# A change to a kernel

A Trainium2 kernel in raw Bass. Each change is traced through the code before it is run; then its result is given, and at the end why.

## The inputs

From the reference program:

~~~python
D_MODEL = 1024
BATCH = 1
SEQ = 256
DEPTH = 2
DEC_BATCH = 8
DEC_SEQ = 8
PAST_LEN = 1024
PAGE_SIZE = 128
N_META = 16
N_HEADS = 16
N_KV_HEADS = 2
HEAD_DIM = D_MODEL // N_HEADS
GROUP = N_HEADS // N_KV_HEADS
ATT_W = N_HEADS * HEAD_DIM
KV_W = N_KV_HEADS * HEAD_DIM
WINDOW = 128
BLOCK = 128
ATT_SCALE = HEAD_DIM ** -0.5
REC_W = 5 * D_MODEL // 4
REC_BLOCKS = 16
REC_BW = REC_W // REC_BLOCKS
CONV_W = 4
LRU_C = 8.0
D_FF = 3 * D_MODEL
N_EXPERTS = 8
TOP_K = 2
EXPERT_FF = 3 * D_MODEL // 2
N_DENSE = (DEPTH + 1) // 2
N_MOE = DEPTH // 2
IN_SIZES = (ATT_W, KV_W, KV_W, REC_W, REC_W, D_MODEL, D_MODEL)
IN_W = sum(IN_SIZES)
RMS_EPS = 1e-6
kernel_name = 'hybrid_swa_sink_rglru_moe_step'
~~~

The reference program's inputs, by name, type and shape:

~~~text
x_prompt: float32 [1, 256, 1024]
x_sample: float32 [8, 8, 1024]
cache_k: float32 [2, 8, 128, 2, 64]
cache_v: float32 [2, 8, 128, 2, 64]
state_conv: float32 [2, 8, 3, 1280]
state_rglru: float32 [2, 8, 1280]
meta_tokens: float32 [16, 1024]
ln_mix: float32 [2, 1024]
w_in: float32 [2, 1024, 5888]
attn_sinks: float32 [2, 16]
w_conv: float32 [2, 4, 1280]
b_conv: float32 [2, 1280]
w_rg_a: float32 [2, 16, 80, 80]
b_rg_a: float32 [2, 1280]
w_rg_i: float32 [2, 16, 80, 80]
b_rg_i: float32 [2, 1280]
rg_lambda: float32 [2, 1280]
w_att_proj: float32 [2, 1024, 1024]
w_rec_proj: float32 [2, 1280, 1024]
w_out: float32 [2, 1024, 1024]
ln_ffn: float32 [2, 1024]
w_ffn_gate: float32 [1, 1024, 3072]
w_ffn_up: float32 [1, 1024, 3072]
w_ffn_down: float32 [1, 3072, 1024]
w_router: float32 [1, 1024, 8]
b_router: float32 [1, 8]
w_exp_gate: float32 [1, 8, 1024, 1536]
w_exp_up: float32 [1, 8, 1024, 1536]
w_exp_down: float32 [1, 8, 1536, 1024]
ln_final: float32 [1024]
~~~

## The kernel

This version passes the check below. Parts that the changes do not touch are left out, as marked.

~~~python
from contextlib import ExitStack
import numpy as np
import concourse.bass as bass
from concourse import mybir
F32 = mybir.dt.float32
F32R = mybir.dt.float32r
I32 = mybir.dt.int32
U32 = mybir.dt.uint32
ALU = mybir.AluOpType
ACT = mybir.ActivationFunctionType
AX = mybir.AxisListType.X
P = 128
D = 1024
KD = D // P
META, SEQ, SB, SS = 16, 256, 8, 8
TP = META + SEQ
TS = SB * SS
T = TP + TS
WIN = 128
HD = 64
REC = 1280
KR = REC // P
CW = 4
EP = CW - 1 + SS
EXT = CW - 1 + TP + SB * EP
C = EXT - (CW - 1)
FF = 3072
KF = FF // P
EFF = 1536
NE = 8
SLOTS = 128
EPS = 1e-6
BASE_ADDR = 16512
NT, TR = 3, T // 3
CH = 8 * P
N_IN = 46
N_G, N_A, N_R, N_O = 8, 8, 10, 8
N_Q, N_MG = 20, 16
C_I, N_I = N_Q - 2, N_MG + 2
N_U = 12
C_G = N_Q + N_MG
C_Y = C_G + N_G
C_A = C_Y + KR
C_R = C_A + N_A
C_O = C_R + N_R
K1 = 6
SCANS = {0: (4, 5), 2: (6, 7), 3: (8, 9)}
REC_STEPS = {2: (0, 1, 2), 3: (3, 4), 4: (5, 6), 5: (7, 8), 6: (9,)}
N_MIX = N_IN + N_G + N_A + N_R + N_O
N_FFN = 3 * KF
N_EXP = 36
# ... lines 52 to 58 stand in the diff
SC_BANK = [0, 1, 4, 5, 6, 7, 2, 3]
TOK_BANK = [2, 3, 4, 5, 6, 2]
DUMP = T
ATT_UNITS = [("A", 0), ("A", 1), ("A", 2), ("B", 0), ("B", 1), ("A", 3)] + [("B", u) for u in range(2, 8)] +\
    [("C", 0)] + [("D", u) for u in range(4)]
NU = len(ATT_UNITS)
ATT_W = {"A": 128, "B": 256, "C": 144, "D": 136}
ATT_N = {"A": 4, "B": 2, "C": 2, "D": 2}
SINK0 = {"A": 0, "B": 16, "C": 32, "D": 34}
CONST_SIZES = [("ident", 128), ("ones", 128), ("mA", 256), ("mB", 256), ("mC", 144), ("mD", 136),
               ("tri", 128), ("iota", 128), ("rank", 24), ("valid", 24)]
PAR_SIZES = [("ln_mix", 8), ("ln_ffn", 8), ("w_conv", 40), ("b_conv", 10), ("b_a", 10), ("b_i", 10),
             ("lam", 10), ("sinks", 36)]
def offsets(sizes):
    out, at = {}, 0
    for name, n in sizes:
        out[name] = (at, at + n)
        at += n
    return out, at
CONST, N_CONST = offsets(CONST_SIZES)
PAR, N_PAR = offsets(PAR_SIZES)
GATE_IN = [[0, 1], [0, 1, 2], [1, 2, 3], [2, 3, 4], [3, 4]]
STATE_IN = KR * (SB * 3 + SB)
STATE_OUT = KR * (3 + SB * 3 + 1 + SB)
def build_step(nc, w_mix, w_ffn, w_moe, x_in, consts_in, par_in, misc_in, state_in, kc_in, vc_in,
               o_y, o_kp, o_vp, o_ks, o_vs, o_state):
    with ExitStack() as ctx:
        slab = ctx.enter_context(nc.sbuf_tensor("slab", [P, 212800 // 4], F32))
        base = BASE_ADDR
        used = {}
        def at(name, shape, dt, off):
            n = int(np.prod(shape[1:])) * 4
            assert off + n <= 212800, (name, off + n)
            used[name] = (off, off + n)
            return nc.alloc_sbuf_tensor_at(name, shape, dt, offset=base + off)
        x = at("x", [P, KD, T], F32, 0)
        raw = at("raw", [P, RING, CH], F32, 10752)
        whi = [at(f"whi{i}", [P, 8, P], F32R, 27136 + 8192 * i) for i in range(SPLIT)]
        wlo = [at(f"wlo{i}", [P, 8, P], F32R, 31232 + 8192 * i) for i in range(SPLIT)]
        xnh = at("xnh", [P, KD, T], F32R, 43520)
        xnl = at("xnl", [P, KD, T], F32R, 54272)
        atth = at("atth", [P, KD, T], F32R, 156736)
        attl = at("attl", [P, KD, T], F32R, 65024)
        qkx = at("qkx", [P, 20, T], F32, 65024)
        gates = at("gates", [P, 16, T], F32, 92864)
        yr = at("yr", [P, KR, T], F32, 114368)
        R_, E_, XC_, I_ = 127808, 142208, 156736, 171136
        rg = at("rg", [P, KR, C], F32, R_)
        ext = at("ext", [P, KR, EXT], F32, E_)
        xc = at("xc", [P, KR, C], F32, XC_)
        ig = at("ig", [P, KR, C], F32, I_)
        xch = at("xch", [P, KR, C], F32R, 78464)
        xcl = at("xcl", [P, KR, C], F32R, E_)
        vnew = at("vnew", [SS, SB, P], F32, I_)
        sp = [at(f"sp{i}", [P, 512], F32, I_ + 4096 + 2048 * i) for i in range(2)]
        pt = [at(f"pt{i}", [P, 4, P], F32, I_ + 8192 + 2048 * i) for i in range(2)]
        asq = at("asq", [P, KR, C], F32, E_)
        mul = at("mul", [P, KR, C], F32, 78464)
        hs = at("hs", [P, KR, C], F32, E_)
        rect = at("rect", [P, KR, T], F32, I_)
        rech = at("rech", [P, KR, T], F32R, R_)
        recl = at("recl", [P, KR, T], F32R, 78464)
        mgh = at("mgh", [P, KD, T], F32R, 43520)
        mgl = at("mgl", [P, KD, T], F32R, XC_)
        sq = at("sq", [P, KD, T], F32, I_)
        nt = at("nt", [P, KD, T], F32, E_)
        rms = at("rms", [P, T], F32, E_ + 10752)
        rstd = at("rstd", [P, T], F32, I_ + 12096)
        xuh = at("xuh", [P, KD, T], F32R, 129536)
        xul = at("xul", [P, KD, T], F32R, I_)
        ssq = [at(f"ssq{i}", [P, T], F32, XC_ + 10752 + 1344 * i) for i in range(2)]
        acc = at("acc", [P, T], F32, I_ + 10752)
        ssq0 = at("ssq0", [P, KD, T], F32, 92864)
        hfh = at("hfh", [P, KF, T], F32R, 65024)
        hfl = at("hfl", [P, KF, T], F32R, 97280)
        sg = [at(f"sg{i}", [P, T], F32, XC_ + 1344 * i) for i in range(2)]
# ... lines 135 to 141 stand in the diff
        xe = [at(f"xe{i}", [P, D], F32, 10752 + 4096 * i) for i in range(2)]
        xeh = [at(f"xeh{i}", [P, KD, SLOTS], F32R, 18944 + 8192 * i) for i in range(2)]
        xel = [at(f"xel{i}", [P, KD, SLOTS], F32R, 23040 + 8192 * i) for i in range(2)]
        esg = at("esg", [P, 512], F32, 35328)
        eh = at("eh", [P, 512], F32, 37376)
        hth = [at(f"hth{i}", [P, 4, SLOTS], F32R, 39424 + 4096 * i) for i in range(2)]
        htl = [at(f"htl{i}", [P, 4, SLOTS], F32R, 41472 + 4096 * i) for i in range(2)]
        ys = at("ys", [P, D], F32, 47616)
        yeh = at("yeh", [P, D], F32R, 47616)
        yel = at("yel", [P, D], F32R, 14848)
        selt = at("selt", [P, T], F32R, 51712)
        lgt = at("lgt", [P, T], F32, XC_ + 10752)
        xg = [at(f"xg{i}", [P, T], F32, 152576 + 1344 * i) for i in range(2)]
# ... lines 155 to 162 stand in the diff
        kc = at("kc", [P, SB, WIN + SS], F32, o); o += 4352
        vc = at("vc", [P, SB, P], F32, o); o += 4096
        vp = at("vp", [P, 3, P], F32, o); o += 1536
        cst = at("cst", [P, N_CONST], F32, o); o += (N_CONST * 4 + 31) // 32 * 32
        par = at("par", [P, 2, N_PAR], F32, o); o += (2 * N_PAR * 4 + 31) // 32 * 32
# ... lines 168 to 174 stand in the diff
            o += (n * 4 + 31) // 32 * 32
            return t
        c1 = small("c1", 20); c2 = small("c2", 20); cm = small("cm", 20)
        sp_e = small("sp_e", 20); sp_z = small("sp_z", 20); sp_p = small("sp_p", 20); sp_q = small("sp_q", 20)
        nsink = small("nsink", 72)
        eps = small("eps", 1)
        mx = [small(f"mx{i}", 4) for i in range(2)]
        neg = [small(f"neg{i}", 4) for i in range(2)]
        dsk = [small(f"dsk{i}", 4) for i in range(2)]
        esk = [small(f"esk{i}", 4) for i in range(2)]
        rsum = [small(f"rsum{i}", 4) for i in range(2)]
        rinv = [small(f"rinv{i}", 4) for i in range(2)]
        lg = small("lg", 24); lg2 = small("lg2", 24); eq = small("eq", 24); oh1 = small("oh1", 24)
        oh2 = small("oh2", 24); top1 = small("top1", 3); top2 = small("top2", 3); rk = small("rk", 3)
        dlt = small("dlt", 3); e2 = small("e2", 3); w1 = small("w1", 3); w2 = small("w2", 3)
        msk = small("msk", 24, F32R); cwt = small("cwt", 24); pm = small("pm", 24)
        rr = small("rr", 24 * NR, F32R)
        scales = small("scales", 2 * NE); cnt = small("cnt", 1); c_a = small("c_a", 1)
        nit = small("nit", 3, I32); idx = small("idx", NE, U32)
        wr9 = small("wr9", KD * 9); e9 = small("e9", 9)
        trir = small("trir", P, F32R); onesr = small("onesr", P, F32R); zero = small("zero", P)
        dump = small("dump", 1); tokoff = small("tokoff", NT)
        rms3 = small("rms3", NT); rt3 = small("rt3", NT)
        ps = [ctx.enter_context(nc.psum_tensor(f"ps{i}", [P, 512], F32)) for i in range(8)]
        def sem(name):
            return ctx.enter_context(nc.semaphore(name))
        consts_loaded, par_loaded = sem("consts_loaded"), sem("par_loaded")
        x_loaded = [sem(f"x_loaded{i}") for i in range(4)]
        raw_loaded = [sem(f"raw_loaded{i}") for i in range(RING)]
        mraw_loaded = [sem(f"mraw_loaded{i}") for i in range(MRING)]
        hi_done, lo_done, pe_chunk = sem("hi_done"), sem("lo_done"), sem("pe_chunk")
        mhi_done, mlo_done, mpe_chunk = sem("mhi_done"), sem("mlo_done"), sem("mpe_chunk")
        sq_done, acc_done, sumsq_done, rms_done = sem("sq_done"), sem("acc_done"), sem("sumsq_done"), sem("rms_done")
        xu_hi, xu_lo = sem("xu_hi"), sem("xu_lo")
        nt_done, xhi_done, xlo_done = sem("nt_done"), sem("xhi_done"), sem("xlo_done")
        x_added, z_evac = sem("x_added"), sem("z_evac")
        ext_history, ext_ready, conv_saved, xc_split = sem("ext_history"), sem("ext_ready"), sem("conv_saved"), sem("xc_split")
        gate_evac = sem("gate_evac")
        kcache_loaded, vcache_loaded, state_loaded = sem("kcache_loaded"), sem("vcache_loaded"), sem("state_loaded")
        qt_ready = sem("qt_ready")
        k_ready, vt_mm, v_ready = sem("k_ready"), sem("vt_mm"), sem("v_ready")
        yr_ready, gates_ready = sem("yr_ready"), sem("gates_ready")
        s_mm, s_neg, p_exp, p_norm = sem("s_mm"), sem("s_neg"), sem("p_exp"), sem("p_norm")
        pt_mm, pt_copied, pv_mm, o_evac = sem("pt_mm"), sem("pt_copied"), sem("pv_mm"), sem("o_evac")
        xc_used, att_hi, att_lo = sem("xc_used"), sem("att_hi"), sem("att_lo")
        ap_post, rp_post, mg_split = sem("ap_post"), sem("rp_post"), sem("mg_split")
        lru_pair, m2_done, m_sqrt = sem("lru_pair"), sem("m2_done"), sem("m_sqrt")
        h_saved, scan_done = sem("h_saved"), sem("scan_done")
        rec_ready, rec_hi, rec_split = sem("rec_ready"), sem("rec_hi"), sem("rec_split")
        ffn_g, ffn_u, ffn_silu = sem("ffn_g"), sem("ffn_u"), sem("ffn_silu")
        ffn_h, ffn_hi, ffn_lo = sem("ffn_h"), sem("ffn_hi"), sem("ffn_lo")
        act_step, dve_step = sem("act_step"), sem("dve_step")
# ... lines 227 to 233 left out
        router_mm, logits_t, logits_mm = sem("router_mm"), sem("logits_t"), sem("logits_mm")
# ... lines 235 to 241 left out
        m_silu, m_h, t_mm, ht_hi, ht_lo = sem("m_silu"), sem("m_h"), sem("t_mm"), sem("ht_hi"), sem("ht_lo")
        ye_done, scattered, ysum_loaded, ysum_mm = sem("ye_done"), sem("scattered"), sem("ysum_loaded"), sem("ysum_mm")
        st_mm, st_evac, y_half, round_added = sem("st_mm"), sem("st_evac"), sem("y_half"), sem("round_added")
        ye_hi, ye_lo, sc_mm, m_add = sem("ye_hi"), sem("ye_lo"), sem("sc_mm"), sem("m_add")
        out_done, kv_out_done, state_out_done = sem("out_done"), sem("kv_out_done"), sem("state_out_done")
        def const(name):
            a, b = CONST[name]
            return cst[:, a:b]
        ident, ones = const("ident"), const("ones")
        def p_(l, name):
            a, b = PAR[name]
            return par[:, l, a:b]
        lnf, wrt, brt = misc[:, 0:8], misc[:, 8:72], misc[:, 72:96]
        def seqs(t):
            end = t.shape[2]
            return t[:, :, end - SB * EP:end].rearrange("p k (b e) -> p k b e", e=EP)
        def gain(n):
            return lnf if n == 4 else p_(n // 2, "ln_ffn" if n % 2 else "ln_mix")
        def att_part(u):
            kind, i = ATT_UNITS[u]
            o = ps[7]
            if kind == "A":
                return qkx[:, 2 * i:2 * i + 2, 0:P], o[:, 0:256].rearrange("p (k n) -> p k n", k=2)
            if kind == "B":
                return qkx[:, i, P:2 * P], o[:, 0:P]
            first = 2 * P if kind == "C" else TP + 16 * i
            return qkx[:, 0:KD, first:first + 16], o[:, 0:P].rearrange("p (h s) -> p h s", h=KD)
        block = ctx.enter_context(nc.Block())
        @block.sync
        def _(sy):
            sy.dma_start(raw[:, 0, :], w_mix[0, 0]).then_inc(raw_loaded[0], 16)
            sy.dma_start(par[:, :, :], par_in).then_inc(par_loaded, 16)
            for q in range(4):
                sy.dma_start(x[:, 2 * q:2 * q + 2, :], x_in[:, 2 * q:2 * q + 2, :]).then_inc(x_loaded[q], 16)
            sy.dma_start(raw[:, 1, :], w_mix[0, 1]).then_inc(raw_loaded[1], 16)
            sy.dma_start(cst[:, 0:256], consts_in[:, 0:256]).then_inc(consts_loaded, 16)
            def stream(src, c0, n):
                first = 0
                if c0 == 0:
                    for j in range(2, RING):
                        sy.dma_start(raw[:, j, :], src[j]).then_inc(raw_loaded[j], 16)
                    first = RING
                    sy.dma_start(cst[:, 256:N_CONST], consts_in[:, 256:N_CONST]).then_inc(masks_loaded, 16)
                    sy.dma_start(misc[:, :], misc_in).then_inc(masks_loaded, 16)
                with sy.Fori(first // 4, n // 4) as i:
                    for j in range(4):
                        sy.wait_ge(lo_done, i * 4 + (c0 + j + 1 - RING))
                        sy.dma_start(raw[:, (c0 + j) % RING, :], src[i * 4 + j]).then_inc(raw_loaded[(c0 + j) % RING], 16)
            stream(w_mix[0], 0, N_MIX)
            stream(w_ffn, N_MIX, N_FFN)
            stream(w_mix[1], BASE[1], N_MIX)
            sy.wait_ge(pe_chunk, BASE[1] + C_O)
            sy.wait_ge(mg_split, 2 * KD)
# ... lines 295 to 302 stand in the diff
            n_turns = sy.value_load(nit[0:1, 1:2], min_val=N_MOE // MRING - 1, max_val=3 * N_MOE // MRING - 1)
            with sy.Fori(0, n_turns) as i:
                for j in range(MRING):
                    sy.wait_ge(mpe_chunk, i * MRING + (j + 1))
                    sy.dma_start(mraw[j][:, :], w_moe[(i + 1) % (N_MOE // MRING) * MRING + j]).then_inc(mraw_loaded[j], 16)
            for j in range(LEAD):
                sy.wait_ge(mpe_chunk, n_turns * MRING + (j + 1))
                sy.dma_start(mraw[j][:, :], w_moe[j]).then_inc(mraw_loaded[j], 16)
            for k in range(KD):
                sy.wait_ge(nt_done, 2 * KD + k + 1)
                sy.dma_start(o_y[:, k, :], nt[:, k, :]).then_inc(out_done, 16)
            sy.wait_ge(out_done, 16 * KD)
        @block.gpsimd
        def _(pool):
            def add_squares(n):
                def squares(k):
                    return ssq0[:, k, :] if n == 0 else ssq[k % 2][:, :]
                for k in range(1, KD):
                    pool.wait_ge(sq_done, KD * n + k + 1)
                    if k > 1:
                        pool.wait_ge(acc_done, (KD - 1) * n + k - 1)
                    pool.tensor_tensor(acc[:, :], squares(0) if k == 1 else acc[:, :], squares(k), ALU.add).then_inc(acc_done, 1)
            for l in range(2):
                z0 = N_IN * l
                if l == 0:
                    pool.wait_ge(x_loaded[3], 16)
                else:
                    pool.wait_ge(kv_out_done, 16 * 5)
                    pool.wait_ge(pv_mm, NU)
                pool.dma_start(kc[:, :, 0:WIN], kc_in[l]).then_inc(kcache_loaded, 16)
                pool.dma_start(vc[:, :, :], vc_in[l]).then_inc(vcache_loaded, 16)
                pool.dma_start(stin[:, :], state_in[l]).then_inc(state_loaded, 16)
                if l == 0:
                    add_squares(0)
                else:
                    add_squares(2)
                pool.wait_ge(xlo_done, KD * (l + 1))
                pool.wait_ge(state_loaded, 16 * (l + 1))
                pool.memset(ext[:, :, 0:3], 0.0).then_inc(ext_history, 1)
                pool.tensor_copy(seqs(ext)[:, :, :, 0:3], stin[:, 0:240].rearrange("p (k b j) -> p k b j", k=KR, b=SB))\
                    .then_inc(ext_history, 1)
                pool.wait_ge(z_evac, z0 + 1)
                pool.wait_ge(kcache_loaded, 16 * (l + 1))
                pool.tensor_copy(kc[:, :, WIN:WIN + SS], qkx[:, 8, TP:T].rearrange("p (b s) -> p b s", b=SB))\
                    .then_inc(k_ready, 1)
                if l == 1:
                    pool.wait_ge(state_out_done, 16)
                pool.wait_ge(ext_ready, 2 * (l + 1))
                pool.tensor_copy(stout[:, 0:30].rearrange("p (k j) -> p k j", k=KR), ext[:, :, TP:TP + 3])\
                    .then_inc(conv_saved, 1)
                pool.tensor_copy(stout[:, 30:270].rearrange("p (k b j) -> p k b j", k=KR, b=SB), seqs(ext)[:, :, :, SS:EP])\
                    .then_inc(conv_saved, 1)
                pool.wait_ge(k_ready, l + 1)
                pool.wait_ge(z_evac, z0 + 2)
                pool.dma_start(o_kp[l], qkx[:, 8, TP - WIN:TP]).then_inc(kv_out_done, 16)
                pool.dma_start(o_vp[l], qkx[:, 9, TP - WIN:TP]).then_inc(kv_out_done, 16)
# ... lines 359 to 367 left out
                for t in range(KR):
# ... lines 369 to 371 left out
                    pool.tensor_tensor(rect[:, t, 0:TP], hs[:, t, 0:TP], yr[:, t, 0:TP], ALU.mult)
                    pool.tensor_tensor(rect[:, t, TP:T].rearrange("p (b s) -> p b s", b=SB), seqs(hs)[:, t, :, 3:EP],
                                       yr[:, t, TP:T].rearrange("p (b s) -> p b s", b=SB), ALU.mult).then_inc(rec_ready, 1)
                pool.tensor_copy(stout[:, 270:280].rearrange("p (k j) -> p k j", k=KR), hs[:, :, TP - 1:TP])\
# ... lines 376 to 391 left out
            pool.dma_start(tok_d[DUMP:DUMP + SLOTS, :].rearrange("p (a f) -> p a f", f=P), zeros).then_inc(tok_written, 16)
            for half, copied in ((0, tok_a), (1, tok_b)):
                for t in range(NT):
# ... lines 395 to 399 left out
            def idle(n):
                pool.tensor_tensor(spare[:, n:n + 1], zero[:, 0:1], zero[:, 0:1], ALU.add).then_inc(pool_passed, 1)
            def gather(e, r):
# ... lines 403 to 405 left out
                pool.wait_ge(tok_written, 16 * (2 * NT + 1))
# ... lines 407 to 410 left out
            with pool.Fori(0, n_rounds) as r:
                for e in range(NE):
                    gather(e + 1, r)
                    if e == 0:
                        for t in range(NT):
                            pool.dma_start(ysum_d[TR * t:TR * t + TR, :].rearrange("p (a f) -> p a f", f=P),
                                           zeros[0:TR]).then_inc(zero_done, 16)
                        pool.dma_start(ysum_d[DUMP:DUMP + SLOTS, :].rearrange("p (a f) -> p a f", f=P), zeros).then_inc(zero_done, 16)
                    if e < NE - 1:
                        if e == 0:
                            pool.wait_ge(zero_done, r * (16 * (NT + 1)) + 16 * (NT + 1))
# ... lines 422 to 428 left out
                    if e == NE - 2:
                        pool.wait_ge(scattered, r * (16 * (NE - 1)) + 16 * (NE - 1))
                        idle(22)
                        for t in range(NT):
                            pool.dma_start(ysum[0:TR, t, :], ysum_d[TR * t:TR * t + TR, :]).then_inc(ysum_loaded, 16)
                pool.wait_ge(ysum_loaded, r * (16 * NT) + 16 * NT)
# ... lines 435 to 441 left out
        def _(act):
# ... lines 443 to 482 left out
            for l in range(2):
# ... lines 484 to 527 left out
                copy(vp[0:TP - 256, 2, :], ps[6][0:TP - 256, 256:384]).then_inc(v_ready, 1)
# ... lines 529 to 613 left out
                    def gate_silu(m, i=0):
                        q = m % 2
                        act.wait_ge(ffn_g, i * 2 + (m + 1))
                        if m >= 2:
                            act.wait_ge(ffn_h, i * 2 + (m - 1))
                        nc.scalar.activation(sg[q][:, :], gt[q][:, :], ACT.Silu).then_inc(ffn_silu, 1)
                    for j in range(4):
                        hi(f0 + j + 2)
                        if j % 2 == 0:
                            gate_silu(j // 2)
                    with act.Fori(0, KF // 2 - 1) as i:
                        for j in range(4):
                            hi(f0 + 4 + j + 2, i, 4)
                            if j % 2 == 0:
                                gate_silu(2 + j // 2, i)
                    for k in range(KD):
                        hi(f0 + 2 * KF + 3 * k + 2)
                        hi(f0 + 2 * KF + 3 * k + 3)
                        if k < KD - 1:
                            hi(f0 + 2 * KF + 3 * k + 4)
                        high(2, k)
                        square(2, k)
                    hi(f0 + 3 * KF + 1)
            def mhi(q, r=0):
                act.wait_ge(mraw_loaded[q % MRING], r * (16 * N_MOE // MRING) + 16 * (q // MRING + 1))
                if q >= MSPLIT:
                    act.wait_ge(mpe_chunk, r * N_MOE + (q - MSPLIT + 1))
                copy(mwhi[q % MSPLIT][:, :, :], mraw[q % MRING][:, :].rearrange("p (k n) -> p k n", n=512)).then_inc(mhi_done, 1)
            for k in range(KD):
                if k < KD - 2:
                    hi(c0 + C_O + k + 2)
                act.wait_ge(x_added, KD * 2 + k + 1)
                if k > 1:
                    act.wait_ge(acc_done, (KD - 1) * 3 + (1 if k == 2 else k - 2))
                nc.scalar.activation(ssq[k % 2][:, :], x[:, k, :], ACT.Square).then_inc(sq_done, 1)
                if k > 1:
                    act.wait_ge(tok_mm, k - 1)
                nc.scalar.activation(xg[k % 2][:, :], x[:, k, :], ACT.Copy, scale=gain(3)[:, k:k + 1]).then_inc(xg_done, 1)
                if k in (3, 5, 6):
                    mhi({3: 2, 5: 3, 6: 4}[k])
                if k == 4:
                    act.wait_ge(tok_mm, 4)
                    for t in range(NT):
                        copy(xt[0:TR, t, 0:512], ps[TOK_BANK[t]][0:TR, :]).then_inc(tok_a, 1)
                if k == 6:
                    mhi(5)
                if k == 5:
                    nc.scalar.activation(rms3[:, 0:1], eps[:, :], ACT.Sqrt)
            act.wait_ge(tok_mm, KD)
            for t in range(NT):
                copy(xt[0:TR, t, 512:D], ps[TOK_BANK[NT + t]][0:TR, :]).then_inc(tok_b, 1)
            act.wait_ge(logits_mm, 1)
            nc.scalar.activation(rms3[0:TR, :], ps[3][0:TR, 0:9 * NT].rearrange("p (t n) -> p t n", n=9)[:, :, 8], ACT.Sqrt,
# ... lines 667 to 672 stand in the diff
            nc.scalar.activation(sp_e[0:TR, 0:NT], rms3[0:TR, :], ACT.Silu)
            def high_rows(e, f, r):
                act.wait_ge(xt_mm, r * (2 * NE) + (2 * e + f + 1))
                copy(xeh[e % 2][:, 4 * f:4 * f + 4, :], ps[5 + f][:, :].rearrange("p (k n) -> p k n", k=4)).then_inc(xe_hi, 1)
            def expert(e, r):
                if e == 0:
                    high_rows(0, 0, r)
                    high_rows(0, 1, r)
                last = e == NE - 1
                for j in range(N_EXP):
                    if not (last and j >= N_EXP - 3):
                        mhi(e * N_EXP + j + LEAD, r)
                    if j in (3, 11, 23):
                        n = 3 * e + (3, 11, 23).index(j)
                        act.wait_ge(mpe_chunk, r * N_MOE + (e * N_EXP + j + 1))
                        if n:
                            act.wait_ge(m_h, r * (3 * NE) + n)
                        if e == 0:
                            act.wait_ge(cw_ready, r + 2)
                        else:
                            act.wait_ge(idx_ready, r * NE + (e + 1))
                        nc.scalar.activation(esg[:, :], ps[0][:, :], ACT.Silu, scale=scales[:, 2 * e + 1:2 * e + 2]).then_inc(m_silu, 1)
                    if j in (12, 24, 30):
                        n = 3 * e + (12, 24, 30).index(j)
                        act.wait_ge(t_mm, r * (3 * NE) + (n + 1))
                        copy(hth[n % 2][:, :, :], ps[4][:, :].rearrange("p (k n) -> p k n", k=4)).then_inc(ht_hi, 1)
                    if not last and j in (20, 28):
                        high_rows(e + 1, j // 28, r)
                    if last and j == 2:
                        act.wait_ge(st_mm, r + 1)
                        copy(selt[:, :], ps[7][:, 0:T]).then_inc(st_evac, 1)
                if e:
                    act.wait_ge(scattered, r * (16 * (NE - 1)) + 16 * e)
                for h in range(2):
                    if last and h == 0:
                        act.wait_ge(y_half, r + 1)
                    else:
                        act.wait_ge(mpe_chunk, r * N_MOE + (e * N_EXP + N_EXP))
                    dst = yeh if last else ys
                    nc.scalar.activation(dst[:, 512 * h:512 * h + 512], ps[2 + h][:, :], ACT.Copy,
                                         scale=scales[:, 2 * e:2 * e + 1]).then_inc(ye_hi if last else ye_done, 1)
                if last:
                    for j in range(N_EXP - 3, N_EXP):
                        mhi(e * N_EXP + j + LEAD, r)
            with act.Fori(0, n_rounds) as r:
                for e in range(NE):
                    expert(e, r)
            for k in range(KD):
                act.wait_ge(m_add, first_sum + k)
                nc.scalar.activation(sq[:, k, :], x[:, k, :], ACT.Square).then_inc(sq_done, 1)
            root(4)
        @block.vector
        def _(ve):
# ... lines 726 to 787 left out
            def mlo(q, r=0):
                ve.wait_ge(mhi_done, r * N_MOE + (q + 1 - N_OWN))
                v.tensor_tensor(mwlo[q % MRING][:, :, :], mraw[q % MRING][:, :].rearrange("p (k n) -> p k n", n=512),
                                f32(mwhi[q % MSPLIT][:, :, :]), ALU.subtract).then_inc(mlo_done, 1)
# ... lines 792 to 803 left out
            for l in range(2):
# ... lines 805 to 820 left out
                def lines():
                    ve.wait_ge(z_evac, N_IN * l + 12)
                    v.tensor_copy(ext[:, :, 3:3 + TP], qkx[:, 10:20, 0:TP]).then_inc(ext_ready, 1)
                    v.tensor_copy(seqs(ext)[:, :, :, 3:EP],
                                  qkx[:, 10:20, TP:T].rearrange("p k (b s) -> p k b s", b=SB)).then_inc(ext_ready, 1)
# ... lines 826 to 884 left out
                for s in range(N_I + 1):
# ... lines 886 to 893 left out
                    if s == 5:
                        ve.wait_ge(z_evac, N_IN * l + N_Q)
                        v.tensor_copy(qt[:, 0:128].rearrange("p (h s) -> p h s", h=KD), qkx[:, 0:8, 256:TP])
                        v.tensor_copy(qt[:, 128:].rearrange("p (b h s) -> p h b s", b=SB, h=KD),
                                      qkx[:, 0:8, TP:T].rearrange("p h (b s) -> p h b s", b=SB)).then_inc(qt_ready, 1)
# ... lines 899 to 967 left out
                for m in range(KD):
# ... lines 969 to 977 left out
                    if l == 1:
                        if m == 0:
                            ve.wait_ge(iota_mm, 1)
                            v.tensor_scalar(dump[:, :], ps[6][:, 0:1], float(DUMP), None, ALU.add).then_inc(iota_read, 1)
                            for t in range(NT):
# ... lines 983 to 986 left out
                        if 4 <= m:
                            mlo(m - 2)
# ... lines 989 to 1038 left out
            def per_row(t):
                return t[rows, :].unsqueeze(2).to_broadcast([TR, NT, NE])
# ... lines 1041 to 1044 left out
            step(v.tensor_tensor(e3(lg), ps[3][rows, 0:9 * NT].rearrange("p (t n) -> p t n", n=9)[:, :, 0:NE], e3(lg), ALU.add))
            rank = const("rank")
            def largest(lgt_, top, oh):
                step(v.tensor_reduce(top[rows, :], e3(lgt_), AX, ALU.max))
                step(v.tensor_tensor(e3(eq), e3(lgt_), per_row(top), ALU.is_equal))
                step(v.tensor_tensor(eq[rows, :], eq[rows, :], rank[rows, :], ALU.mult))
                step(v.tensor_reduce(rk[rows, :], e3(eq), AX, ALU.max))
                step(v.tensor_tensor(e3(oh), rank[rows, :].rearrange("p (t e) -> p t e", e=NE), per_row(rk), ALU.is_equal))
            largest(lg, top1, oh1)
            step(v.scalar_tensor_tensor(out=lg2[rows, :], in0=oh1[rows, :], scalar=-3.0e38, in1=lg[rows, :], op0=ALU.mult, op1=ALU.add))
            largest(lg2, top2, oh2)
            v.tensor_tensor(msk[rows, :], oh1[rows, :], oh2[rows, :], ALU.add).then_inc(mask_ready, 1)
            step(v.reciprocal(rt3[rows, :], rms3[rows, :]))
            step(v.tensor_tensor(dlt[rows, :], top2[rows, :], top1[rows, :], ALU.subtract))
            v.tensor_tensor(dlt[rows, :], dlt[rows, :], rt3[rows, :], ALU.mult).then_inc(top_gap, 1)
            def select(e):
                for t in range(NT):
                    ins = v.tensor_scalar(sel[rows, t, :], const("iota")[rows, :], 1.0, pm[rows, NE * t + e:NE * t + e + 1],
                                          ALU.add, ALU.is_equal)
                ins.then_inc(sel_built, 1)
            def row_numbers():
                return v.tensor_tensor(rr[rows, :].rearrange("p (t e n) -> p t e n", t=NT, n=NR)[:, :, :, 0],
                                     tokoff[rows, :].unsqueeze(2).to_broadcast([TR, NT, NE]), e3(pm), ALU.subtract)
            def both_scales(e):
                return v.tensor_reduce(scales[:, 2 * e:2 * e + 2], ps[7][:, 1:5].rearrange("p (s n) -> p s n", n=2), AX, ALU.add)
            def slot_rows(e, r, bank=7):
                ve.wait_ge(idx_mm, r * NE + (e + 1))
                e = e % NE
                if e:
                    both_scales(e)
                v.tensor_tensor(idx[:, e:e + 1], ps[bank][:, 0:1], dump[:, :], ALU.add).then_inc(idx_ready, 1)
            ve.wait_ge(pos_mm, 1)
            step(v.scalar_tensor_tensor(out=pm[rows, :], in0=ps[4][rows, 0:24], scalar=1.0, in1=f32(msk[rows, :]), op0=ALU.add, op1=ALU.mult))
            step(row_numbers())
            select(0)
            ve.wait_ge(pos_mm, 2)
            step(v.tensor_reduce(cnt[rows, :], ps[0][rows, 0:8], AX, ALU.max))
            slot_rows(0, 0)
            step(v.tensor_scalar(c_a[rows, :], cnt[rows, :], float(SLOTS), None, ALU.is_gt))
            step(v.tensor_scalar(cnt[rows, :], cnt[rows, :], float(2 * SLOTS), None, ALU.is_gt))
            step(v.tensor_tensor(cnt[rows, :], cnt[rows, :], c_a[rows, :], ALU.add))
            v.tensor_scalar(nit[rows, 0:1], cnt[rows, :], 1.0, None, ALU.add)
            v.tensor_scalar(nit[rows, 1:2], cnt[rows, :], float(N_MOE // MRING), float(N_MOE // MRING - 1), ALU.mult, ALU.add)
            v.tensor_scalar(nit[rows, 2:3], cnt[rows, :], float(2 * KD), float(KD + 1), ALU.mult, ALU.add).then_inc(rounds_ready, 1)
            ve.wait_ge(top_exp, 1)
            step(v.tensor_scalar(w1[rows, :], e2[rows, :], 1.0, None, ALU.add))
            step(v.reciprocal(w1[rows, :], w1[rows, :]))
            step(v.tensor_tensor(w2[rows, :], e2[rows, :], w1[rows, :], ALU.mult))
            step(v.tensor_tensor(e3(oh1), e3(oh1), per_row(w1), ALU.mult))
            step(v.tensor_tensor(e3(oh2), e3(oh2), per_row(w2), ALU.mult))
            step(v.tensor_tensor(cwt[rows, :], oh1[rows, :], oh2[rows, :], ALU.add))
            cols = rr[rows, :].rearrange("p (s n) -> p s n", n=NR)
            cols4 = rr[rows, :].rearrange("p (t e n) -> p t e n", t=NT, n=NR)
            v.tensor_copy(cols[:, :, 1], cwt[rows, :])
            step(v.tensor_copy(cols4[:, :, :, 3], per_row(rt3)))
# ... lines 1100 to 1105 stand in the diff
                ve.wait_ge(xe_hi, r * (2 * NE) + (2 * e + f + 1))
                v.tensor_tensor(xel[e % 2][:, 4 * f:4 * f + 4, :], ps[5 + f][:, :].rearrange("p (k n) -> p k n", k=4),
                                f32(xeh[e % 2][:, 4 * f:4 * f + 4, :]), ALU.subtract).then_inc(xe_lo, 1)
            def expert(e, r):
                if e == 0:
                    low_rows(0, 0, r)
                    low_rows(0, 1, r)
                last = e == NE - 1
                for j in range(N_EXP):
                    if not (last and j >= N_EXP - 3):
                        mlo(e * N_EXP + j + LEAD, r)
                    if e == 0 and j == 2:
                        ve.wait_ge(cw_mm, r + 1)
                        both_scales(0).then_inc(cw_ready, 1)
                    if e < NE - 1 and j == 4:
                        if e == 0:
                            ve.wait_ge(cw_mm, r + 1)
                        else:
                            ve.wait_ge(idx_mm, r * NE + (e + 1))
                        select(e + 1)
                    if e < NE - 1 and j == 6:
                        slot_rows(e + 1, r)
                    if j in (7, 15, 27):
                        n = 3 * e + (7, 15, 27).index(j)
                        ve.wait_ge(mpe_chunk, r * N_MOE + (e * N_EXP + j + 1))
                        ve.wait_ge(m_silu, r * (3 * NE) + (n + 1))
                        if n:
                            ve.wait_ge(t_mm, r * (3 * NE) + n)
                        v.scalar_tensor_tensor(out=eh[:, :], in0=ps[1][:, :], scalar=scales[:, 2 * e + 1:2 * e + 2], in1=esg[:, :],
                                               op0=ALU.mult, op1=ALU.mult).then_inc(m_h, 1)
                    if j in (12, 24, 30):
                        n = 3 * e + (12, 24, 30).index(j)
                        ve.wait_ge(ht_hi, r * (3 * NE) + (n + 1))
                        v.tensor_tensor(htl[n % 2][:, :, :], ps[4][:, :].rearrange("p (k n) -> p k n", k=4),
                                        f32(hth[n % 2][:, :, :]), ALU.subtract).then_inc(ht_lo, 1)
                    if e < NE - 1 and j in (20, 28):
                        low_rows(e + 1, j // 28, r)
                    if last and 26 <= j <= 33:
                        m = j - 26
                        ve.wait_ge(ysum_mm, r * KD + (m + 1))
                        v.tensor_tensor(x[:, m, :], ps[5 + m % 3][:, 0:T], x[:, m, :], ALU.add).then_inc(m_add, 1)
                    if last and j == 22:
                        ve.wait_ge(st_mm, r + 1)
                        v.tensor_scalar(pm[rows, :], pm[rows, :], float(SLOTS), None, ALU.subtract).then_inc(pm_next, 1)
                        ve.wait_ge(pm_next, r * 2 + 1)
                        row_numbers().then_inc(pm_next, 1)
                        ve.wait_ge(pm_next, r * 2 + 2)
                        select(0)
                    if last and j == 34:
                        slot_rows(NE, r)
                if last:
                    for h in range(2):
# ... lines 1158 to 1165 left out
                    for j in range(N_EXP - 3, N_EXP):
                        mlo(e * N_EXP + j + LEAD, r)
# ... lines 1168 to 1174 left out
        def _(pe):
# ... lines 1176 to 1193 left out
            for l in range(2):
# ... lines 1195 to 1212 left out
                for t in range(3):
                    a, b = 128 * t, min(128 * t + 128, TP)
                    nc.tensor.transpose(ps[6][0:b - a, 128 * t:128 * t + 128], vt[:, a:b], ident)
                for b in range(SB):
                    ins = nc.tensor.transpose(ps[(5, 7)[b // 4]][0:SS, 128 * (b % 4):128 * (b % 4) + 128],
                                              vt[:, TP + SS * b:TP + SS * b + SS], ident)
                ins.then_inc(vt_mm, 1)
                def scores(u):
# ... lines 1221 to 1233 left out
                    for i in range(2):
                        for g in range(2):
# ... lines 1236 to 1239 left out
                            elif kind == "D":
                                b = 2 * k + i
                                w = ATT_W["D"]
                                ins = mm(bank[r, w * i:w * i + w], qt[r, 128 + 64 * b:192 + 64 * b], kc[r, b, :], start=True, stop=True)
                            elif i == 0 and kind == "B":
                                ins = mm(bank[:, 0:256], qkx[r, k, 128:256], qkx[r, 8, 0:256], start=True, stop=True)
                            elif i == 0:
                                ins = mm(bank[:, 0:144], qt[r, 0:128], qkx[r, 8, 128:TP], start=True, stop=True)
# ... lines 1248 to 1267 left out
                def values(u):
# ... lines 1269 to 1273 left out
                    for g in range(2):
# ... lines 1275 to 1281 left out
                        elif kind == "C":
                            few = TP - 256
# ... lines 1284 to 1341 left out
                def feature(k):
# ... lines 1343 to 1347 left out
                    for t in range(NT):
                        ins = nc.tensor.transpose(ps[TOK_BANK[NT * (k // 4) + t]][0:TR, P * (k % 4):P * (k % 4) + P],
# ... lines 1350 to 1393 left out
            pe.wait_ge(tok_a, NT)
            pe.wait_ge(logits_t, 1)
            for t in range(NT):
                ins = nc.tensor.transpose(ps[3][0:TR, 9 * t:9 * t + 9], lgt[0:9, TR * t:TR * t + TR], ident[0:9, 0:9])
            ins.then_inc(logits_mm, 1)
# ... lines 1399 to 1407 left out
            for s in range(NT):
                ins = mm(ps[0][0:TR, 0:8], onesr[0:TR, 0:TR], msk[0:TR, NE * s:NE * s + NE], start=s == 0, stop=s == NT - 1)
            ins.then_inc(pos_mm, 1)
            def slot_rows(e, bank=7):
                for t in range(NT):
                    ins = mm(ps[bank][:, 0:NR], sel[0:TR, t, :], rr[0:TR, NR * (NE * t + e):NR * (NE * t + e) + NR],
                             start=t == 0, stop=t == NT - 1)
# ... lines 1415 to 1423 left out
            def expert(e, r):
                c0 = e * N_EXP
                def passes(j, lhs_h, lhs_l, out, n, start, stop, low_rows=None):
                    hi, lo = mwhi[(c0 + j) % MSPLIT], mwlo[(c0 + j) % MRING]
# ... lines 1428 to 1481 left out
                def sums(m):
                    if m == 0:
                        pe.wait_ge(st_evac, r + 1)
                        pe.wait_ge(ysum_loaded, r * (16 * NT) + 16 * NT)
                    if m >= 3:
                        pe.wait_ge(m_add, r * (2 * KD) + (m - 2))
                    for t in range(NT):
# ... lines 1489 to 1499 left out
                if last:
                    pe.wait_ge(idx_ready, r * NE + NE)
                    for t in range(NT):
                        ins = nc.tensor.transpose(ps[7][:, TR * t:TR * t + TR], sel[0:TR, t, :].bitcast(F32), ident[0:TR, 0:TR])
# ... lines 1504 to 1551 left out
            pe.wait_ge(tok_b, NT)
# ... lines 1553 to 1559 left out
def kernel(**inputs):
# ... lines 1561 to 1608 left out
    tokens = np.concatenate([f["meta_tokens"], f["x_prompt"][0], f["x_sample"].reshape(TS, D)])
# ... lines 1610 to 1615 left out
    consts = np.concatenate([
        np.eye(P), np.ones((P, P)), np.tile(m_a, (1, 2)), mask(p, 256), mask(p % 16, 144), mask(p % 8, 136),
        (p < np.arange(P)[None, :]) * 1.0, np.broadcast_to(np.arange(SLOTS), (P, SLOTS)),
# ... lines 1619 to 1654 left out
    return (np.ascontiguousarray(y[META:TP])[None], np.ascontiguousarray(y[TP:]).reshape(SB, SS, D),
# ... lines 1656 to 1659 left out
~~~

## The check

Each version is built for the chip and then run in the instruction-level simulator with its race detector on. The run must end, and the outputs must be finite and agree with the reference within bounds. A version can fail by a data race, a semaphore race, a deadlock, NaN or inf, wrong values, a read of memory that it has not written, or a refusal by the build. The simulator fills memory that was never written with NaN and refuses most reads of bytes that still belong to an earlier tile.

## Change 1, to the kernel above

~~~diff
--- before.py
+++ after.py
@@ -52,7 +52,7 @@
 N_MOE = NE * N_EXP
 BASE = [0, N_MIX + N_FFN]
 RING, SPLIT = 4, 2
-MRING, MSPLIT, LEAD = 24, 7, 6
+MRING, MSPLIT, LEAD = 24, 8, 7
 N_OWN, N_EARLY = 2, 18
 NR = 6
 N_WARM = 12
@@ -135,7 +135,7 @@
         hh = at("hh", [P, T], F32, XC_ + 2688)
         gt = [at(f"gt{i}", [P, T], F32, XC_ + 4032 + 1344 * i) for i in range(2)]
         ut = at("ut", [P, T], F32, XC_ + 6720)
-        mraw_at = [54272 + 4096 * i + (28672 if i >= N_EARLY else 0) for i in range(MRING)]
+        mraw_at = [54272 + 4096 * i + (32768 if i >= N_EARLY else 0) for i in range(MRING)]
         mraw = [at(f"mraw{i}", [P, CH], F32, a) for i, a in enumerate(mraw_at)]
         mwlo = [at(f"mwlo{i}", [P, 2, 512], F32R, a) for i, a in enumerate(mraw_at)]
         mwhi = [at(f"mwhi{i}", [P, 2, 512], F32R, 128000 + 4096 * i) for i in range(MSPLIT)]
@@ -155,8 +155,6 @@
         xt = at("xt", [P, NT, D], F32, 170176)
         ysum = at("ysum", [P, NT, D], F32, 14848)
         acc3 = at("acc3", [P, T], F32, 182464)
-        sel = at("sel", [P, NT, SLOTS], F32R, 183808)
-        spare = at("spare", [P, 32], F32, 185344)
         tok_d = nc.dram_tensor("tok_d", [T + SLOTS, D], F32)
         ysum_d = nc.dram_tensor("ysum_d", [T + SLOTS, D], F32)
         o = 185536
@@ -168,7 +166,9 @@
         misc = at("misc", [P, 8 + 64 + 24], F32, o); o += 384
         stin = at("stin", [P, STATE_IN], F32, o); o += STATE_IN * 4
         stout = at("stout", [P, STATE_OUT], F32, o); o += STATE_OUT * 4
-        qt = at("qt", [P, (TP - 256 + TS) * 8], F32, o); o += 2560
+        qt = at("qt", [P, (TP - 256 + TS) * 8], F32, o)
+        sel = at("sel", [P, NT, SLOTS], F32R, o)
+        spare = at("spare", [P, 32], F32, o + 1536); o += 2560
         def small(name, n, dt=F32):
             nonlocal o
             t = at(name, [P, n], dt, o)
@@ -295,8 +295,9 @@
             for j in range(MRING):
                 if j == N_EARLY:
                     sy.wait_ge(pe_chunk, BASE[1] + N_MIX)
+                if j == N_EARLY + 1:
+                    sy.wait_ge(logits_mm, 1)
                 if j == N_EARLY + 2:
-                    sy.wait_ge(logits_mm, 1)
                     sy.wait_ge(tok_written, 16 * (2 * NT + 1))
                 sy.dma_start(mraw[j][:, :], w_moe[j]).then_inc(mraw_loaded[j], 16)
             sy.wait_ge(rounds_ready, 1)
@@ -667,6 +668,7 @@
                                  bias=eps[0:TR, :], scale=1.0 / D).then_inc(rms3_done, 1)
             act.wait_ge(top_gap, 1)
             nc.scalar.activation(e2[0:TR, :], dlt[0:TR, :], ACT.Exp).then_inc(top_exp, 1)
+            mhi(6)
             act.wait_ge(rounds_ready, 1)
             n_rounds = act.value_load(nit[0:1, 0:1], min_val=1, max_val=3)
             first_sum = act.value_load(nit[0:1, 2:3], min_val=KD + 1, max_val=2 * (2 * KD) + KD + 1)
@@ -1100,6 +1102,7 @@
             v.tensor_tensor(cols[:, :, 2], cwt[rows, :], f32(cols[:, :, 1]), ALU.subtract)
             v.tensor_tensor(cols4[:, :, :, 4], per_row(rt3), f32(cols4[:, :, :, 3]), ALU.subtract).then_inc(cw_ready, 1)
             v.memset(c_a[:, :], 0.0).then_inc(round_added, 1)
+            mlo(6)
             ve.wait_ge(rounds_ready, 1)
             n_rounds = ve.value_load(nit[0:1, 0:1], min_val=1, max_val=3)
             def low_rows(e, f, r):
~~~

### Trace

1. Hunks in order.
 - Constants: MSPLIT 7 to 8, LEAD 6 to 7. These touch the `mwhi` slots, the `mhi`/`mlo` indices and the tail loads.
 - `mraw_at`: slots 18 to 23 move up by 4096 bytes, and `mwlo` with them.
 - `sel` and `spare` leave 183808 and 185344.
 - `sel` and `spare` now lie inside `qt`.
 - Sync queue: the `logits_mm` wait moves from j = 20 to j = 19.
 - Scalar queue: `mhi(6)` is added after `top_exp`.
 - Vector queue: `mlo(6)` is added after `round_added`.

2. Addresses. `mwhi` now covers 128000 + 8*4096 = 160768, with slot 6 at 152576–156672 and slot 7 at 156672–160768. `mraw` 0–17 covers 54272–128000. Slot 18 starts at 54272 + 73728 + 32768 = 160768, exactly where `mwhi` ends. Slots 19 to 23 start at 164864, 168960, 173056, 177152 and 181248, and slot 23 ends at 185344. The block of small tensors starts at `o = 185536`. No ring buffer overlaps another.

3. Do the first loads into the shifted slots land on live data? `lgt` is 167488–168832, now in slot 19. `ssq[1]` is 168832–170176, in slots 19 and 20. `xt` is 170176–182464, in slots 20 to 23. `acc3` is 182464–183808, in slot 23, which was not so before. Slot 18 and slot 19 also cover part of `mgl` (156736–167488); `sy.wait_ge(pe_chunk, BASE[1] + N_MIX)` at j = 18 stands after the last projection chunk. For `lgt`, the transposes that read it increment `logits_mm`, and the wait is now at j = 19, the slot that holds `lgt`. Slots 20 and up come after `tok_written` 16*(2*NT+1), which covers the DMAs out of `xt`.

4. Is `acc3` finished before slot 23 is loaded? Its consuming line is left out. Column 8 of each group in `ps[3]` feeds `rms3` with `scale=1.0 / D`, so it is the sum of squares, and it passes through row 8 of `lgt` before the transposes that post `logits_mm`. The reading of the squares therefore precedes `logits_mm`, and j = 23 is issued after that wait.

5. Older users of 181248–185344: `rect` ends at 184576, `ig` at 185536, `acc` is 181888–183232 and `rstd` 183232–184576. In layer 1 `rect` and `ig` feed the output projections, which end before `BASE[1] + N_MIX`. The router norm uses `acc3` and `rms3`. What remains is the final norm, in step 10.

6. `sel` and `spare` in `qt`. `qt` is 640 floats, 2560 bytes; `sel` takes 3*128*4 = 1536, `spare` 128 more, to 1664. The last readers of `qt` are layer 1 score matmuls on TensorE. `select(0)` first follows `ve.wait_ge(pos_mm, 1)`, posted by a matmul issued much later; the Trainium skill's TensorE page says matmuls complete in program order, so the scores have read `qt`. The `qt` writes are on VectorE itself and were already consumed by TensorE. `spare` is only written by `idle`, which is called after the token copies; those rest on `tok_a`/`tok_b`, which follow `tok_mm` and so the attention. Rows `0:TR` of `sel` are written before TensorE reads those rows. This aliasing closes.

7. `mhi(6)` on ScalarE: q = 6 is below MSPLIT, so it waits only `mraw_loaded[6]` >= 16. Slot 6 is among the first 18 loads and waits for nothing in the MoE part. It writes `mwhi[6]`, 152576–156672, which covers both `xg` buffers (152576–155264). Is `xg` still being read? ScalarE has passed `act.wait_ge(tok_mm, KD)` and `act.wait_ge(logits_mm, 1)`, so the transposes and the router products are complete. `hs`, up to 156608, was used before the output projection. No conflict.

8. Counts. `mlo(q)` waits `mhi_done` >= q + 1 - 2. ScalarE splits 2, 3, 4, 5, then 6: five increments, and `mlo(6)` needs 5. VectorE runs `mlo(2)` to `mlo(5)` at m = 4 to 7, then `mlo(6)`; the expert loop now starts at 0 + 0 + 7 = 7. No chunk is skipped or done twice. Could the two new waits close a cycle? ScalarE reaches `mhi(6)` after `top_gap`, posted by VectorE earlier than `mlo(6)`. Also `rounds_ready` and `cw_ready` are issued ahead of `mlo(6)`. No cycle.

9. Steady state. At step j ScalarE splits c0+j+7 and waits `mpe_chunk` >= c0+j+7-8+1 = c0+j; formerly c0+j+6-7+1, the same. First trip: q = 7 writes `mwhi[7]` without a wait; its old contents, `mgl`, are dead by step 3. Middle, e = 3, j = 10: c0 = 108, q = 125, slot 125 % 8 = 5, wait 118; chunk 117 also has 117 % 8 = 5, so its reader is done. `mraw` slot 125 % 24 = 5 needs 16*6. Last expert, c0 = 252: before the delayed three, j = 32 gives q = 291 and wait 284. The delayed ones give 292 to 294, with waits up to 287. Tail loads: `range(LEAD)` gives slots 0 to 6, and chunks 288 to 294 use 288 % 24 = 0 up to 6, at count 13. For one round `n_turns` is 11, so the load of slot 6 waits 264 + 7 = 271. All are met. In a second round q = 7 has no `mpe_chunk` wait, yet ScalarE has already waited for `mpe_chunk` 288 when it wrote the second half of `yeh`; 288 % 8 = 0 makes the round boundary line up with TensorE's `(c0 + j) % MSPLIT`.

10. The final norm against slot 23 and the tail splits. `sq` is 171136–181888 and `acc` and `rstd` lie in slot 23, which holds chunk 287 at the end. ScalarE's h = 1 copy waits `mpe_chunk` 7*36+36 = 288 before it reaches the final squares, so every read of slots 20 to 23 is complete. `rstd` follows the sum. The tail splits write `mwhi[0]` to `[6]` up to 156672; `nt` (142208–152960) is written after them. The exact VectorE lines at the end are left out; the tail's highest slot is 6 as before (293 % 7 = 6), so nothing printed exposes a new access there.

11. Legality: the new instructions are the existing copy and subtract forms on SBUF, with float32r outputs as before. `mwhi[7]` is 4096 bytes like the rest. The total of SBUF does not grow, since `o` advances by the same 2560.

12. Weighing. No fault was found. The riskiest new access is the early `mhi(6)` into the `xg` bytes, closed by `act.wait_ge(logits_mm, 1)`; next is slot 23 over `acc3`, closed by the wait moved to `j == N_EARLY + 1`. The residue of doubt is in the unprinted `acc3` reader and closing lines. The forecast is a pass.

Verdict before the run: it passes the check (chance of passing: 88 in 100).

### Result

The version passed the check. It also gave the right result on a Trainium2 chip.

## Why change 1 passed

A near version failed with a data race:

~~~text
RaceCondition: Single-core race (core 0)
WRITE(mraw19_118) without proper synchronization with prior op READ(ssq0_87) which is Pool instruction #120, but this WRITE is only synchronized with Pool instructions through #117. The current op is SDMA packets on HWDGE queue of SP (qSPDynamicHW) engines 0,1,2,3,4,5,6,7,8,9,10,11,12,13,14,15 (#259 on engine 0).
Prior Instruction I-974 :  PL TensorTensor wait:S[acc_done]>=26 out=[dt.float32@acc3_176_set:[[336, 128], [1, 336]]] in=[dt.float32@acc3_176_set:[[336, 128], [1, 336]], dt.float32@ssq0_87_set:[[336, 128], [1, 336]]] op=AluOpType.add  update:S[acc_done]++1
[cut]
~~~

From that version to this one:

~~~diff
--- before.py
+++ after.py
@@ -296,6 +296,7 @@
                 if j == N_EARLY:
                     sy.wait_ge(pe_chunk, BASE[1] + N_MIX)
+                if j == N_EARLY + 1:
+                    sy.wait_ge(logits_mm, 1)
                 if j == N_EARLY + 2:
-                    sy.wait_ge(logits_mm, 1)
                     sy.wait_ge(tok_written, 16 * (2 * NT + 1))
                 sy.dma_start(mraw[j][:, :], w_moe[j]).then_inc(mraw_loaded[j], 16)
@@ -668,4 +669,5 @@
             act.wait_ge(top_gap, 1)
             nc.scalar.activation(e2[0:TR, :], dlt[0:TR, :], ACT.Exp).then_inc(top_exp, 1)
+            mhi(6)
             act.wait_ge(rounds_ready, 1)
             n_rounds = act.value_load(nit[0:1, 0:1], min_val=1, max_val=3)
@@ -1101,4 +1103,5 @@
             v.tensor_tensor(cols4[:, :, :, 4], per_row(rt3), f32(cols4[:, :, :, 3]), ALU.subtract).then_inc(cw_ready, 1)
             v.memset(c_a[:, :], 0.0).then_inc(round_added, 1)
+            mlo(6)
             ve.wait_ge(rounds_ready, 1)
             n_rounds = ve.value_load(nit[0:1, 0:1], min_val=1, max_val=3)
~~~

The change adds `mwhi[7]` (156672–160768), so `mraw` slots 18 to 23 rise by 4096 bytes. Slot 19 becomes 164864–168960. It now holds all of `ssq[0]` (167488–168832), which shares its bytes with `lgt`, and the first 128 bytes of `ssq[1]`. In the passing kernel those `ssq[0]` bytes lay in slot 20 (164864–168960), and `sy.wait_ge(logits_mm, 1)` stood before slot 20's load.

The near version kept that wait at `j == N_EARLY + 2`, after slot 19's load. Its message names exactly this pair: WRITE(mraw19_118) on the SP queue against Pool READ(ssq0_87) in I-974. That add waits `acc_done` >= 26 = 7 * 3 + 5, which fits k = 6, the even buffer `ssq[0]`.

This version waits at `j == N_EARLY + 1`. The squares' sum becomes column 8 of the logits, so `logits_mm` follows the Pool adds; the lines between are left out.

The rule, from the message and the code: a load needs a wait that covers every earlier reader of its bytes on another engine.

The near version also lacked `mhi(6)` and `mlo(6)`. With LEAD 7 the expert loop starts at chunk 7, so chunk 6 would have had no split in the first round. That consequence was not run, since the race was reported first.

The trace in hindsight. The forecast was right. Steps 3 and 4 decided it: slot 19 holds `lgt`, the `logits_mm` wait now precedes it, and "The reading of the squares therefore precedes `logits_mm`". They never name the Pool read of `ssq[0]` in slot 19, the pair the near run reports. Step 12 ranks `mhi(6)` over `xg` and slot 23 over `acc3` as riskiest; slot 23 was already behind the wait at its old place, j = 20.

Step 9, "q = 7 writes `mwhi[7]` without a wait", is false: `mhi` always waits `mraw_loaded`, here slot 7 >= 16; only the `mpe_chunk` wait is skipped. Step 5's list of older users of 181248–185344 is incomplete: it omits `pt[1]` (181376–183424) and the ends of `pt[0]` (to 181376) and `xul` (to 181888), and `ig` is not itself an operand of the output projections. The pass shows no race there.

Step 4 (the reader of `acc3`), step 6 (calls of `idle`) and step 10 (the closing norm) rest partly on left-out lines; the pass settles those doubts for the check.

To carry over. When ring slots shift in memory, list for each slot every older buffer now under it, shared-byte aliases and their readers on other engines included, and check that the wait before that slot's first load covers them. When a lead count grows, check that the newly skipped chunk is still prepared before the loop.
